# A change to a kernel

A Trainium2 kernel in raw Bass. Each change is traced through the code before it is run; then its result is given, and at the end why.

## The inputs

From the reference program:

~~~python
D_MODEL = 1024
BATCH = 1
SEQ = 512
DEPTH = 1
N_META = 16
CHUNK = 128
PAD_FRONT = CHUNK - N_META
D_MIX = D_MODEL
RET_HEADS = 4
RET_DK = D_MIX // 2 // RET_HEADS
RET_DV = D_MIX // 2 // RET_HEADS
MLSTM_HEADS = 4
MLSTM_DH = D_MIX // 2 // MLSTM_HEADS
CONV_K = 5
N_EXPERTS = 16
EC_CAPACITY = 2
D_FF = 128 * ((8 * D_MODEL // 3 + 127) // 128)
ROPE_BASE = 10000.0
EPS = 1e-6
NEG = -1e30
RET_QK = RET_HEADS * RET_DK
RET_V = RET_HEADS * RET_DV
ML_W = MLSTM_HEADS * MLSTM_DH
N_GATES = 4 * MLSTM_HEADS
PROJ_SIZES = (RET_QK, RET_QK, RET_V, RET_V, ML_W, ML_W, ML_W, ML_W, N_GATES)
PROJ_COLS = sum(PROJ_SIZES)
SPLIT_AT = tuple(int(s) for s in np.cumsum(PROJ_SIZES)[:-1])
N_MEM = 256
SSD_D_INNER = D_MODEL
SSD_HEAD_DIM = 64
SSD_HEADS = SSD_D_INNER // SSD_HEAD_DIM
SSD_GROUPS = 4
SSD_HEADS_PER_GROUP = SSD_HEADS // SSD_GROUPS
SSD_STATE = 128
SSD_CONV = 4
SSD_CHUNK = 128
SSD_CONV_DIM = SSD_D_INNER + 2 * SSD_GROUPS * SSD_STATE
DIL_HEADS_PER_GROUP = 4
def setup_inputs(seed=0):
    out = dict(first_inputs(seed))
    for name, value in second_inputs(seed + 1).items():
        if name != "x":
            out[name + "_2"] = value
    return out
def setup_inputs(seed=0):
    import zlib
    import numpy as np
    out = dict(_drawn_inputs(seed))
    spreads = {}
    factors = {'conv_b': 3.337,
     'dil_q_norm_w_2': 6.268,
     'dil_k_norm_w_2': 6.015,
     'mem_norm_w_2': 5.351,
     'mem_q_norm_w_2': 7.268,
     'mem_k_norm_w_2': 5.875,
     'ssd_conv_b_2': 8.0,
     'ssd_d_2': 8.0,
     'ssd_norm_w_2': 5.457,
     'norm_ffn_w_2': 3.942}
    for name, (base, spread) in spreads.items():
        noise = np.random.default_rng([zlib.crc32(name.encode()), seed]).standard_normal(out[name].shape)
        drawn = base * np.exp(spread * noise) if base else spread * noise
        out[name] = jnp.asarray(drawn.astype(out[name].dtype))
    for name, factor in factors.items():
        out[name] = (out[name] * factor).astype(out[name].dtype)
    return out
~~~

## The kernel

This version passes the check below. Parts that the changes do not touch are left out, as marked.

~~~python
from contextlib import ExitStack, contextmanager
import concourse.bass as bass
from concourse import mybir
ALU = mybir.AluOpType
ACT = mybir.ActivationFunctionType
F32 = mybir.dt.float32
I32 = mybir.dt.int32
U32 = mybir.dt.uint32
F32R = mybir.dt.float32r
AX_X = mybir.AxisListType.X
P = 128
D = 1024
KD = D // P
SEQ = 512
# ... lines 15 to 17 left out
EPS = 1e-6
NEG = -1e30
NT = SEQ // P
X_TILES = [(i, P, META + P * i) for i in range(NT)]
META_TILE = (NT, META, 0)
ALL_TILES = X_TILES + [META_TILE]
BY_POSITION = [META_TILE] + X_TILES
HEADS = 4
# ... lines 26 to 41 left out
class Stage:
# ... lines 43 to 49 left out
    def sb(self, name, shape, dt=F32, side="left"):
        return self.stack.enter_context(self.nc.sbuf_tensor(f"{self.name}_{name}", shape, dt, side=side,
                                                            align_bytes=MATMUL_ALIGN if dt == F32R else 32))
    def ps(self, name, shape, dt=F32):
        return self.stack.enter_context(self.nc.psum_tensor(f"{self.name}_{name}", shape, dt))
    def sem(self, name):
        return self.nc.alloc_semaphore(f"{self.name}_{name}")
# ... lines 57 to 61 left out
    before = nc.snapshot_sems()
    yield
    free_semaphores(nc, before)
class InOrder:
    def __init__(self, eng, sem):
        self.eng, self.sem, self.n = eng, sem, 0
    def issue(self, ins):
        self.n += 1
        ins.then_inc(self.sem, 1)
    def settle(self):
        self.eng.wait_ge(self.sem, self.n)
    def __call__(self, ins):
        self.issue(ins)
        self.settle()
def load(nc, name, pairs):
    with Stage(nc, name) as st:
        landed = st.sem("landed")
        with nc.Block() as block:
            @block.sync
            def _(sp):
                for dst, src in pairs:
                    sp.dma_start(dst, src).then_inc(landed, 16)
                sp.wait_ge(landed, 16 * len(pairs))
def normalise(nc, name, x, tiles, gain_col, ident, xT, gain_row=None, kept=None, feed=None, prime=False, loads=(), late_loads=(),
              ahead=None, tile_product=None, gain_in=None, tile_loads=None, side_loads=()):
# ... lines 87 to 89 left out
        ssq = st.sb("ssq", [P, n_tiles])
# ... lines 91 to 93 left out
        scaled = st.sb("scaled", [P, 2, D]) if kept is None else None
        gained = st.sb("gained", [P, 2, KD, P]) if split and kept is None else None
        turned = st.ps("turned", [P, 2, D])
        x_in = [st.sem(f"x_in{n}") for n in range(n_tiles if tile_loads else 0)]
        gain_done, high_done = st.sem("gain_done"), st.sem("high_done")
        cleared, squared, inverted, rooted = (st.sem(s) for s in ("cleared", "squared", "inverted", "rooted"))
        scale_done, turn_done, evac_done = st.sem("scale_done"), st.sem("turn_done"), st.sem("evac_done")
        dve_order, loaded, late_in, side_in = (st.sem(s) for s in ("dve_order", "loaded", "late_in", "side_in"))
        def turned_of(n):
            return turned[:, n % 2, :].rearrange("p (k c) -> p k c", k=KD)[:, :, 0:tiles[n][1]]
# ... lines 104 to 182 left out
                def apply_gain(n):
                    rows = tiles[n][1]
                    if n == 0 and side_loads:
                        dve.wait_ge(side_in, 16 * len(side_loads))
                    dve.wait_ge(turn_done, n + 1)
                    if n >= 2 and split:
                        dve.wait_ge(evac_done, n - 1)
                    gain = gain_col.unsqueeze(2).broadcast_to([P, KD, rows])
                    dve.tensor_tensor(to_split(n), turned_of(n), gain, ALU.mult).then_inc(gain_done, 1)
# ... lines 192 to 215 left out
                def _(pool):
                    feed.pool(pool)
# ... lines 218 to 268 left out
        self.col, self.rows, self.parts, self.tokens, self.after = col, rows, parts, tokens, after
# ... lines 270 to 273 left out
def added_chunks(w, source, x, tiles):
    return [(w[:, :, n * 256:(n + 1) * 256], source, token_jobs(
        tiles, 256, lambda nc, i, r, ps, n=n: nc.vector.tensor_tensor(
# ... lines 277 to 284 left out
def project(nc, name, chunks, wide=256, k_max=KD):
# ... lines 286 to 290 left out
    for _, job in jobs:
# ... lines 292 to 295 left out
        high = st.sb("high", [P, 2, k_max, wide], F32R)
        low = st.sb("low", [P, 2, k_max, wide], F32R)
# ... lines 298 to 312 left out
            def _(sp):
                for c, (w, _, _) in enumerate(chunks):
                    if c >= 2:
                        sp.wait_ge(low_done, c - 1)
                    sp.dma_start(slot_of(raw, c), w).then_inc(raw_in[c % 2], 16)
# ... lines 318 to 358 left out
            def _(act):
                def split(c):
                    act.wait_ge(raw_in[c % 2], 16 * (c // 2 + 1))
                    act.copy(slot_of(high, c), slot_of(raw, c)).then_inc(high_done, 1)
                split_and_take_out(act, "act", split)
            @block.vector
            def _(dve):
                def split(c):
                    dve.wait_ge(high_done, c + 1)
                    dve.tensor_tensor(slot_of(low, c), slot_of(raw, c), slot_of(high, c).bitcast(F32),
                                      ALU.subtract).then_inc(low_done, 1)
                split_and_take_out(dve, "dve", split)
SIDES = 3
class Feed:
    def __init__(self, nc, st, name, chunks, banks=3, wide=256, k_max=KD, pause=(), lead=0, side=(NT, 256),
                 dve_first=False, ring=None, primed=False, offset=0, kept=None):
        self.nc, self.chunks, self.banks, self.dve_first = nc, chunks, banks, dve_first
        self.jobs = [(c, job) for c, (_, _, js, *_) in enumerate(chunks) for job in js]
        self.first, self.last = {}, {}
        for n, (c, _) in enumerate(self.jobs):
# ... lines 379 to 382 left out
        for n, (_, job) in enumerate(self.jobs):
# ... lines 384 to 388 left out
        self.lag = banks - 1
# ... lines 390 to 392 left out
        self.n_chunks, self.ticks = len(chunks), self.when[-1] + banks + 3
        self.begin = self.end = 0
        self.at = {"pe": 0, "act": 0, "dve": 0, "pool": 0, "sp": 0}
# ... lines 396 to 402 left out
        self.raw, self.high, self.low = ring
# ... lines 404 to 428 left out
    def allot(self, ticks):
        assert all(a == self.end for a in self.at.values()), self.at
        self.begin, self.end = self.end, min(self.end + ticks, self.ticks)
    def allot_to(self, tick):
        self.allot(max(0, tick + self.lead - self.end))
    def run_to(self, tick, extra=None, first=None):
        self.run(max(0, tick + self.lead - self.end), extra, first=first)
# ... lines 436 to 438 left out
        self.at[engine] = max(self.at[engine], stop)
# ... lines 440 to 445 left out
        kp, nk, cols = self.chunks[c][0].shape
# ... lines 447 to 460 left out
    def sp(self, sp, r=0, rounds=1):
# ... lines 462 to 556 left out
    def dve(self, dve, r=0, rounds=1):
        for t in self.share("dve", r, rounds):
            self.take_out(dve, "dve", self.job_at.get(t - self.lag))
            self.follow(dve, "dve", t)
# ... lines 561 to 565 left out
    def pool(self, pool, r=0, rounds=1):
        for t in self.share("pool", r, rounds):
            for c in range(1 if self.primed else 0, self.splits()):
                if t == self.split_tick(c) and not (c == 0 and self.dve_first):
                    owner, at = self.chunk(c)
                    pool.wait_ge(owner.high_done, at + 1)
                    pool.tensor_tensor(owner.slot_of(owner.low, at), owner.slot_of(owner.raw, at),
                                       owner.slot_of(owner.high, at).bitcast(F32), ALU.subtract
                                       ).then_inc(owner.low_done, 1)
    def wait_for(self, engine, n):
        eng, count = self.place[n]
        engine.wait_ge(self.taken[eng], count)
    def run(self, ticks=None, extra=None, last=None, first=None):
# ... lines 579 to 581 left out
            def _(sp):
                if extra is not None:
                    extra(sp)
                self.sp(sp)
                if last is not None:
                    last(sp)
            @block.scalar
            def _(act):
                self.act(act)
            @block.vector
            def _(dve):
                if first is not None:
                    first(dve)
                self.dve(dve)
            @block.gpsimd
            def _(pool):
                self.pool(pool)
            @block.tensor
            def _(pe):
                self.pe(pe)
    def load(self, name, pairs, ticks, before=None):
        landed = self.nc.alloc_semaphore(name + "_landed")
# ... lines 604 to 611 left out
def split_of(st, name, shape, side="left"):
# ... lines 613 to 618 left out
            def _(act):
                for src, (high, _) in pairs:
                    act.copy(high, src).then_inc(high_done, 1)
            @block.vector
            def _(dve):
                for n, (src, (high, low)) in enumerate(pairs):
                    dve.wait_ge(high_done, n + 1)
                    dve.tensor_tensor(low, src, high.bitcast(F32), ALU.subtract).then_inc(low_done, 1)
                dve.wait_ge(low_done, len(pairs))
# ... lines 628 to 630 left out
    for n, (i, rows, _) in enumerate(tiles):
        order.issue(dve.bn_stats(stats[:rows, h * n_t + n, :], y[:rows, i, part]))
    order.settle()
    for n, (i, rows, _) in enumerate(tiles):
# ... lines 635 to 641 left out
    for n, (i, rows, _) in enumerate(tiles):
# ... lines 643 to 651 left out
    scale = float(P) ** -0.5
# ... lines 653 to 673 left out
        landed, trig_in, rot_half, rotated, abs_done, soft_done, arg_done = (
            st.sem(s) for s in ("landed", "trig_in", "rot_half", "rotated", "abs_done", "soft_done", "arg_done"))
        exp_done, decay_ready, scored, weighted_ready, mix_done, mix_out = (
            st.sem(s) for s in ("exp_done", "decay_ready", "scored", "weighted_ready", "mix_done", "mix_out"))
        var_ready, root_ready, dve_order, act_order = (
            st.sem(s) for s in ("var_ready", "root_ready", "dve_order", "act_order"))
# ... lines 680 to 694 left out
            def _(pool):
                feed.pool(pool)
# ... lines 697 to 829 left out
        turned = st.ps("turned", [P, len(ALL_TILES), 16])
        moved, abs_done, soft_done, rows_done, turn_done, copied, stored, dve_order, act_order = (
            st.sem(s) for s in ("moved", "abs_done", "soft_done", "rows_done", "turn_done", "copied", "stored",
                                "dve_order", "act_order"))
# ... lines 834 to 879 left out
            def _(pool):
                feed.pool(pool)
# ... lines 882 to 893 left out
            def _(sp):
                for g in range(4):
                    sp.dma_start(gates[:, g, :], gates16[g * HEADS:(g + 1) * HEADS, :]).then_inc(moved, 16)
                feed.sp(sp, 0, 2)
                sp.wait_ge(rows_done, 1)
                sp.dma_start(scratch, top[:, :, :]).then_inc(stored, 16)
                feed.sp(sp, 1, 2)
                sp.wait_ge(stored, 16)
def clear(nc, name, aps, value=0.0):
    with Stage(nc, name) as st:
        done = st.sem("done")
        with nc.Block() as block:
            @block.vector
            def _(dve):
                for ap in aps:
                    dve.memset(ap, value).then_inc(done, 1)
                dve.wait_ge(done, len(aps))
def mlstm(nc, io, qk, v1, mo, y, g_col, exp_col, max_dram, feed, mo_last):
    scale = float(P) ** -0.5
# ... lines 913 to 931 left out
        landed, scored, raw_ready, arg_ready, exp_ready, weight_ready, mix_done, mix_out = (
            st.sem(s) for s in ("landed", "scored", "raw_ready", "arg_ready", "exp_ready", "weight_ready",
                                "mix_done", "mix_out"))
        var_ready, root_ready, gn_in, dve_order = (
            st.sem(s) for s in ("var_ready", "root_ready", "gn_in", "dve_order"))
# ... lines 937 to 964 left out
            def _(pool):
                feed.pool(pool)
# ... lines 967 to 1118 left out
def turn_rows(nc, name, x, tiles, ident, xT, k_tiles=KD, feed=None):
    split = isinstance(xT, tuple)
    with Stage(nc, name) as st:
        turned = st.ps("turned", [P, 2, D])
        turn_done, high_done, taken = st.sem("turn_done"), st.sem("high_done"), st.sem("taken")
        def turned_of(n):
            return turned[:, n % 2, 0:k_tiles * P].rearrange("p (k c) -> p k c", k=k_tiles)[:, :, 0:tiles[n][1]]
# ... lines 1126 to 1141 left out
            def _(act):
                for n in range(len(tiles)):
                    if split:
                        act.wait_ge(turn_done, n + 1)
                        act.copy(part(xT[0], n), turned_of(n)).then_inc(high_done, 1)
                    if feed is not None:
                        feed.act(act, n, len(tiles))
# ... lines 1149 to 1162 left out
                def _(pool):
                    feed.pool(pool)
                @block.sync
                def _(sp):
                    feed.sp(sp)
# ... lines 1168 to 1179 left out
        turned = st.ps("turned", [P, 1024])
        taken = st.sem("taken")
        u_stored, h_stored, logits_done, shifted, exp_done, aff_done, turn_done, idx_done, slot_turned = (
            st.sem(s) for s in ("u_stored", "h_stored", "logits_done", "shifted", "exp_done", "aff_done",
                                "turn_done", "idx_done", "slot_turned"))
        dve_order = st.sem("dve_order")
# ... lines 1186 to 1198 left out
            def _(pool):
                for q in range(FF_AHEAD):
                    for half in range(2):
                        pool.wait_ge(ring.high_done, 2 * q + half + 1)
                        ring.make_low(pool, q, half).then_inc(ring.low_done, 1)
# ... lines 1204 to 1253 left out
            def _(act):
                act.wait_ge(shifted, 1)
                act.activation(logits[:, :, :], logits[:, :, :], ACT.Exp).then_inc(exp_done, 1)
                for q in range(FF_RING):
                    act.wait_ge(ring.raw_in[q], 16)
                    for half in range(2):
                        act.copy(ring.half_of(ring.high, q, half), ring.half_of(ring.raw, q, half)
                                 ).then_inc(ring.high_done, 1)
# ... lines 1262 to 1264 left out
FF_BLOCKS = [b for c in range(FF_N) for b in [("gate", c), ("up", c)] + ([("down", c - 2)] if c >= 2 else [])]
# ... lines 1266 to 1277 left out
        self.high = st.sb("expert_high", [P, FF_RING, KD * FF_CHUNK], F32R)
        self.raw_in = [st.sem(f"expert_raw_in{s}") for s in range(FF_RING)]
        self.low = [st.sb(f"expert_low{q}", [P, KD * FF_CHUNK], F32R) for q in range(FF_AHEAD)]
# ... lines 1281 to 1297 left out
    def load(self, sp, e, q):
        kind, c = FF_BLOCKS[q]
        first, width = FF_CHUNKS[c]
        src = self.tensors[kind][bass.ds(e, 1)].squeeze(0)[:, KD * first:KD * (first + width)]
        sp.dma_start(self.slot_of(self.raw, q)[:, 0:KD * width], src).then_inc(self.raw_in[q % FF_RING], 16)
# ... lines 1303 to 1312 left out
    at = {b: q for q, b in enumerate(FF_BLOCKS)}
    block_of, half_of, raw, high, low, raw_in, high_done, low_done = (
        ring.block_of, ring.half_of, ring.raw, ring.high, ring.low, ring.raw_in, ring.high_done, ring.low_done)
# ... lines 1316 to 1336 left out
        silu_done, hidden_done, turn_done, t_high_done, t_low_done, result_out, y_added, result_free = (
            st.sem(s) for s in ("silu_done", "hidden_done", "turn_done", "t_high_done", "t_low_done",
                                "result_out", "y_added", "result_free"))
# ... lines 1340 to 1364 left out
            def _(sp):
                def loads(e, first):
                    for q in range(first, FF_NB):
                        sp.wait_ge(low_done, (e * FF_NB + q) * 2 + 2)
                        ring.load(sp, e, q)
                loads(0, FF_RING + FF_AHEAD)
                with sp.Fori(1, EXPERTS) as e:
                    loads(e, 0)
# ... lines 1373 to 1428 left out
                    def turn(c):
                        s, width = c % 2, FF_CHUNKS[c][1]
                        slot = turn_slot(c)
                        pe.wait_ge(hidden_done, e * FF_N + c + 3)
                        pe.wait_ge(t_low_done, e * FF_N + c + (2 if c in (0, FF_N - 1) else 1))
                        for t in range(width // P):
                            last = pe.transpose(turn_p[:, slot, t * CAP:(t + 1) * CAP],
                                                hidden[:, s, t * P:(t + 1) * P], ident[:CAP, :CAP])
                        last.then_inc(turn_done, 1)
# ... lines 1438 to 1557 left out
def first_block(nc, io, h, h_dram, ident, dbg=None):
# ... lines 1559 to 1563 left out
    with Stage(nc, "b1") as st:
        cols = st.sb("cols", [P, COLS_1_N])
        h_pairs = [(h[:, 0:NT, :], io["x"][0].rearrange("(i p) d -> p i d", p=P)),
                   (h[0:META, NT, :], io["meta_tokens"])]
        def gain(name):
            a, n = COLS_1[name]
            return cols[:, a:a + n]
        gains = Stage(nc, "gains")
        gain_in = gains.sem("gain_in")
        with Stage(nc, "mix") as mx:
            normed = Stage(nc, "normed1")
# ... lines 1575 to 1721 left out
N_MEM = 256
# ... lines 1723 to 1726 left out
SSD_CONV = 4
XBC = D + 2 * SSD_GROUPS * P
XBC_TILES = XBC // P
DIL = ((128, 1), (512, 4), (2048, 16))
DIL_J = 4
DIL_HD = 64
DIL_HEADS = len(DIL) * DIL_J
DIL_W = DIL_HEADS * DIL_HD
MEM_HD = 192
MEM_W = HEADS * MEM_HD
# ... lines 1737 to 1744 left out
PEER_HEADS = 8
# ... lines 1746 to 1748 left out
SEQ_TILES = [(i, P, P * i) for i in range(NT)]
# ... lines 1750 to 1754 left out
def rms_groups(nc, name, xs, groups, width, gain, feed=None):
    n = len(xs)
    with Stage(nc, name) as st:
        squares = st.sb("squares", [P, 2, groups * width])
        ssq = st.sb("ssq", [P, n, groups])
        squared, summed, inverted, rooted, dve_order = (
            st.sem(s) for s in ("squared", "summed", "inverted", "rooted", "dve_order"))
        def grouped(ap):
            return ap.rearrange("p (g w) -> p g w", g=groups)
        with nc.Block() as block:
            @block.scalar
            def _(act):
                for i in range(n):
                    if i >= 2:
                        act.wait_ge(summed, i - 1)
                    act.activation(squares[:, i % 2, :], xs[i], ACT.Square).then_inc(squared, 1)
                if feed is not None:
                    feed.act(act, 0, 3)
                act.wait_ge(inverted, 1)
                act.activation(ssq[:, :, :], ssq[:, :, :], ACT.Sqrt).then_inc(rooted, 1)
# ... lines 1775 to 1777 left out
            def _(dve):
                order = InOrder(dve, dve_order)
                for i in range(n):
                    dve.wait_ge(squared, i + 1)
                    dve.tensor_reduce(ssq[:, i, :], grouped(squares[:, i % 2, :]), AX_X, ALU.add
                                      ).then_inc(summed, 1)
                dve.wait_ge(summed, n)
                order(dve.tensor_scalar(ssq[:, :, :], ssq[:, :, :], 1.0 / width, EPS, ALU.mult, ALU.add))
                dve.reciprocal(ssq[:, :, :], ssq[:, :, :]).then_inc(inverted, 1)
                if feed is not None:
                    feed.dve(dve, 0, 3)
                dve.wait_ge(rooted, 1)
                for i in range(n):
                    x = grouped(xs[i])
                    order(dve.tensor_tensor(x, x, ssq[:, i, :].unsqueeze(2).broadcast_to([P, groups, width]),
                                            ALU.mult))
                    own = gain[i] if isinstance(gain, list) else gain
                    g = (own.unsqueeze(1).broadcast_to([P, groups, width]) if own.shape[1] == width
                         else grouped(own))
                    order(dve.tensor_tensor(x, x, g, ALU.mult))
                if feed is not None:
                    feed.dve(dve, 2, 3)
            if feed is not None:
                @block.tensor
                def _(pe):
                    feed.pe(pe)
                @block.gpsimd
                def _(pool):
                    feed.pool(pool)
# ... lines 1807 to 1812 stand in the diff
        soft = st.sb("soft", [SSD_HEADS, SEQ])
        acum = st.sb("acum", [SSD_HEADS, SEQ])
        ones = st.sb("ones", [SSD_HEADS, SEQ])
        a = st.sb("a", [SSD_HEADS, 1])
        dt_col = st.sb("dt_col", [P, NT, SSD_HEADS])
        small = st.ps("small", [P, NT, 2, SSD_HEADS])
        turned = st.ps("turned", [P, 2, D])
        abs_done, soft_done, a_done, rows_done, cols_turned, x_turned, x_out, stored, dve_order, act_order = (
            st.sem(s) for s in ("abs_done", "soft_done", "a_done", "rows_done", "cols_turned", "x_turned", "x_out",
                                "stored", "dve_order", "act_order"))
        bias, a_log = COLS_2["dt_bias"][0], COLS_2["a_log"][0]
        with nc.Block() as block:
            @block.vector
            def _(dve):
                order = InOrder(dve, dve_order)
                order(dve.memset(ones[:, :], 1.0))
                order(dve.tensor_scalar(dt_raw[:, :], dt_raw[:, :], cols[:SSD_HEADS, bias:bias + 1], None, ALU.add))
# ... lines 1830 to 1832 left out
                order(dve.scalar_tensor_tensor(dt[:, :], dt_raw[:, :], 0.0, soft[:, :], ALU.max, ALU.add))
# ... lines 1834 to 1841 left out
                for i in range(NT):
                    dve.wait_ge(x_turned, i + 1)
                    order(dve.tensor_copy(xs[:, i, :], turned[:, i % 2, :]))
                    dve.sem_inc(x_out, 1)
# ... lines 1846 to 1851 left out
            def _(act):
                order = InOrder(act, act_order)
                act.activation(a[:, :], cols[:SSD_HEADS, a_log:a_log + 1], ACT.Exp).then_inc(a_done, 1)
                act.wait_ge(abs_done, 1)
                order(act.activation(soft[:, :], soft[:, :], ACT.Exp, scale=-1.0))
                act.activation(soft[:, :], soft[:, :], ACT.Ln, bias=1.0).then_inc(soft_done, 1)
                feed.act(act)
            @block.gpsimd
            def _(pool):
                feed.pool(pool)
# ... lines 1862 to 1884 left out
            def _(sp):
                feed.sp(sp, 0, 2)
                sp.wait_ge(rows_done, 1)
                sp.dma_start(scratch, acum[:, :]).then_inc(stored, 16)
                feed.sp(sp, 1, 2)
                sp.wait_ge(stored, 16)
def ssd(nc, io, xbc, acum_dram, acum_col, x_dt, z, y, feed, z_end):
    ring = 2 * SSD_RATIO
    with Stage(nc, "ssd") as st:
# ... lines 1894 to 1900 left out
        landed, scored, raw_ready, arg_ready, exp_ready, weight_ready, mix_done, mix_out, dve_order = (
            st.sem(s) for s in ("landed", "scored", "raw_ready", "arg_ready", "exp_ready", "weight_ready",
                                "mix_done", "mix_out", "dve_order"))
        rows_in = [st.sem("rows_in0"), st.sem("rows_in1")]
        with nc.Block() as block:
            @block.sync
            def _(sp):
# ... lines 1908 to 1914 left out
                sp.dma_start(keep[:, :, :], io["c_keep"]).then_inc(landed, 16)
                sp.dma_start(skip[:, :], io["ssd_d_row"].partition_broadcast(P)).then_inc(landed, 16)
# ... lines 1917 to 1921 left out
                sp.wait_ge(landed, 32)
            @block.gpsimd
            def _(pool):
                feed.pool(pool)
            @block.scalar
            def _(act):
                for p in range(SSD_HEADS):
                    g = p // SSD_RATIO
                    if p % SSD_RATIO == 0:
                        if p:
                            act.wait_ge(weight_ready, NT * p)
                        for n in range(NT):
                            act.wait_ge(scored, g * NT + n + 1)
                            act.copy(raw[:, n, n * P:], scores[:, (g * NT + n) % 2, n * P:]).then_inc(raw_ready, 1)
# ... lines 1936 to 1942 left out
            def _(dve):
                order = InOrder(dve, dve_order)
                dve.wait_ge(landed, 32)
                def exponents(p, n):
# ... lines 1947 to 1952 left out
                    dve.tensor_scalar(arg[:, m % 3, n * P:], xbc[:, p % ring, n * P:], acum_col[:, n, p:p + 1], 0.0,
                                      ALU.subtract, ALU.min).then_inc(arg_ready, 1)
# ... lines 1955 to 1961 left out
                def take_out(p):
                    part = slice(p * SSD_HD, (p + 1) * SSD_HD)
                    dve.wait_ge(mix_done, NT * (p + 1))
                    dve.scalar_tensor_tensor(y[:, :, part], y[:, :, part], skip[:, p:p + 1],
                                             mixed[:, p % 2, 0:NT * SSD_HD].rearrange("p (i e) -> p i e", i=NT),
                                             ALU.mult, ALU.add).then_inc(mix_out, 1)
# ... lines 1968 to 2012 left out
def rope(nc, io, qk, feed):
# ... lines 2014 to 2017 left out
    with Stage(nc, "rope") as st:
# ... lines 2019 to 2025 left out
        landed, reduced, sines, dve_order = (st.sem(s) for s in ("landed", "reduced", "sines", "dve_order"))
        with nc.Block() as block:
            @block.sync
            def _(sp):
                sp.dma_start(pos_i[:, :], io["positions"]).then_inc(landed, 16)
                sp.dma_start(inv[:, :], io["c_inv"].partition_broadcast(P)).then_inc(landed, 16)
                feed.sp(sp)
                sp.wait_ge(landed, 32)
# ... lines 2034 to 2065 left out
            def _(act):
                feed.act(act, 0, 4)
                act.wait_ge(reduced, 1)
                act.activation(rest[:, :, :, :], rest[:, :, :, :], ACT.Sin).then_inc(sines, 1)
                feed.act(act, 3, 4)
            @block.gpsimd
            def _(pool):
                feed.pool(pool)
            @block.tensor
            def _(pe):
                feed.pe(pe)
def attend(nc, name, units, ident, groups, wide, scale, s, pT, feed):
    n_u = len(units)
    rounds = n_u + 2
    with Stage(nc, name) as st:
# ... lines 2081 to 2083 left out
        turned = st.ps("turned", [P, 2, 512])
        mixed = st.ps("mixed", [P, 512])
        scored, masked, peaked, exped, turn_done, turn_out, mix_done, mix_out, dve_order = (
            st.sem(x) for x in ("scored", "masked", "peaked", "exped", "turn_done", "turn_out", "mix_done",
                                "mix_out", "dve_order"))
        with nc.Block() as block:
            @block.tensor
            def _(pe):
# ... lines 2092 to 2099 left out
                def turn(u):
# ... lines 2101 to 2174 left out
            def _(pool):
                feed.pool(pool)
            @block.sync
            def _(sp):
                feed.sp(sp)
# ... lines 2180 to 2206 left out
        dve_order = InOrder(nc.vector, st.sem("best_order"))
# ... lines 2208 to 2230 left out
        feed = Feed(nc, st, "proj_query", [(w_q[:, :, n * 256:(n + 1) * 256], hnT, [job(2 * n), job(2 * n + 1)])
                                           for n in range(PEER_HEADS)], banks=2, lead=1, dve_first=True)
# ... lines 2233 to 2238 left out
DENSE = NT - 1
# ... lines 2240 to 2250 left out
LATE = 2
ROW_RING = 7
# ... lines 2253 to 2402 left out
def peer_experts(nc, io, hn, hnT, h, ident, found, late, table, a_dram, g_dram, h_dram, out):
# ... lines 2404 to 2414 left out
    with Stage(nc, "peer") as st:
# ... lines 2416 to 2479 left out
        with nc.Block() as block:
# ... lines 2481 to 2571 left out
                def turn(i):
                    pe.wait_ge(select.finished, i + 2)
                    if i >= 1:
                        pe.wait_ge(turn_taken, i)
                    for w, src in enumerate((select.picked[:, 0, :, :].rearrange("p h t -> p (h t)"),
                                             select.picked[:, 1, :, :].rearrange("p h t -> p (h t)"),
                                             select.gates[:, (i + 1) % 2, :])):
                        pe.transpose(ps[:, 6, w * P:(w + 1) * P], src, ident[:, :]).then_inc(turn_done, 1)
# ... lines 2580 to 2705 left out
            def _(dve):
                accumulated = 0
                for q in range(PEER_BLOCKS):
# ... lines 2709 to 2724 left out
                    for task in plan[q]:
# ... lines 2726 to 2742 left out
                        elif kind == "dot":
# ... lines 2744 to 2746 left out
                            dve.scalar_tensor_tensor(row, row, 1.0, hn[:, DENSE, :], ALU.mult, ALU.mult,
                                                     accum_out=dots[:, n:n + 1]).then_inc(row_used, 1)
# ... lines 2749 to 2765 left out
def final_norms(nc, io, h_dram, x, others, ident, uT, feed):
    with Stage(nc, "fin") as st:
        gains = st.sb("gains", [P, 2, D])
        squares = st.sb("squares", [P, 2, D])
        scaled = st.sb("scaled", [P, 2, D])
        ssq = st.sb("ssq", [P, 2, NT])
        rstd = st.sb("rstd", [P, 2, NT])
        turned = st.ps("turned", [P, 2, D])
        x_in = [st.sem(f"x_in{i}") for i in range(NT)]
        gain_in = [st.sem(f"gain_in{w}") for w in range(2)]
        others_in, cleared, dve_order = (st.sem(s) for s in ("others_in", "cleared", "dve_order"))
        squared, inverted, rooted, scale_done = ([st.sem(f"{s}{w}") for w in range(2)] for s in (
            "squared", "inverted", "rooted", "scale_done"))
        turn_done, high_done, low_done = (st.sem(s) for s in ("turn_done", "high_done", "low_done"))
        def part(buf, i):
            return buf[:, :, i * P:(i + 1) * P]
        def turned_of(i):
            return turned[:, i % 2, :].rearrange("p (k c) -> p k c", k=KD)
        with nc.Block() as block:
# ... lines 2785 to 2818 left out
            def _(dve):
                order = InOrder(dve, dve_order)
                dve.memset(ssq[:, :, :], 1.0).then_inc(cleared, 1)
                for s in range(NT + 2):
                    for w, i in ((0, s), (1, s - 1)):
                        if 0 <= i < NT:
                            one = ssq[:, w, i:i + 1]
# ... lines 2826 to 2844 left out
            def _(pool):
                feed.pool(pool)
# ... lines 2847 to 2857 left out
def second_block(nc, io, x, h_dram, ident, out, dbg=None):
# ... lines 2859 to 2864 left out
    x_dram = nc.dram_tensor("scratch_x", [P, NT, D], F32).ap()
    qkv_dram = nc.dram_tensor("scratch_qkv", [NT, P, 3 * DIL_W], F32).ap()
    with Stage(nc, "b2") as st:
        cols = st.sb("cols", [P, COLS_2_N])
        def gain(name):
            a, n = COLS_2[name]
            return cols[:, a:a + n]
        with Stage(nc, "branches") as br:
            normed = Stage(nc, "normed")
# ... lines 2874 to 2918 left out
            def added(n, i, rows, col):
                cols = slice(n * 256, (n + 1) * 256)
                def emit(nc, ps):
                    nc.vector.wait_ge(x_back, 16)
# ... lines 2923 to 2929 left out
            mem_tiles = [(i, P, P * i) for i in range(N_MEM // P)]
            w_kv = io["w_mem_kv_2"][0].rearrange("(k p) c -> p k c", p=P)
            w_o = io["w_out_2"][0].rearrange("(k p) c -> p k c", p=P)
            dil_end = KD
            mkv_end = dil_end + 2 * (2 * MEM_W // 256)
# ... lines 2935 to 2944 left out
            with Stage(nc, "ssdbuf") as s1:
# ... lines 2946 to 2951 left out
                conv_done, silu_done, x_stored = s1.sem("conv_done"), s1.sem("silu_done"), s1.sem("x_stored")
                w0, b0 = COLS_2["conv_w"][0], COLS_2["conv_b"][0]
                def convolved(t):
                    def emit(nc, ps):
# ... lines 2956 to 2958 left out
                        done = SSD_CONV * t
                        for back in range(SSD_CONV):
# ... lines 2961 to 2965 left out
                            else:
                                nc.vector.wait_ge(conv_done, done + back - t)
# ... lines 2968 to 2992 left out
                def store_x(sp):
                    sp.dma_start(x_dram, x[:, 0:NT, :]).then_inc(x_stored, 16)
# ... lines 2995 to 3010 left out
                y_ssd = y
            mq = br.sb("mq", [P, NT, MEM_W])
            dilS = split_of(br, "dilS", [P, dil_k, SEQ])
            with Stage(nc, "dilbuf") as s1:
                qkv = s1.sb("qkv", [P, NT, 3 * DIL_W])
                y = x[:, NT, :].rearrange("p (i c) -> p i c", i=NT)
                q_gain = s1.sb("q_gain", [P, DIL_HD])
                k_gain = s1.sb("k_gain", [P, DIL_HD])
# ... lines 3019 to 3049 left out
                spare = [qkv[:, r, 0:2 * DIL_W].rearrange("p (g w) -> p g w", g=len(DIL)) for r in range(NT)]
                feed.allot(20)
                attend(nc, "dil", units, ident, len(DIL), SEQ, float(DIL_HD) ** -0.5, spare[0:2], spare[2:4], feed)
                feed.run()
                if dbg: dbg("y_dil", y[:, :, :])
                turn_rows(nc, "turn_dil", y, SEQ_TILES, ident, dilS, dil_k)
            free_semaphores(nc, branch_sems)
            normed.stack.close()
            with own_semaphores(nc), Stage(nc, "merge") as s1:
                ssd_side = Stage(nc, "ssdside")
                ssdS = split_of(ssd_side, "ssdS", [P, KD, SEQ], side="right")
                mkv = s1.sb("mkv", [P, N_MEM // P, 2 * MEM_W])
                merged = s1.sb("merged", [P, KD, SEQ])
                q_gain = s1.sb("q_gain", [P, MEM_HD])
                k_gain = s1.sb("k_gain", [P, MEM_HD])
                gated, merged_high, merged_low = (s1.sem(s) for s in ("gated", "merged_high", "merged_low"))
                x_back = s1.sem("x_back")
                mem_side = Stage(nc, "memside")
                mem = mem_side.sb("mem", [P, N_MEM // P, D], side="right")
# ... lines 3069 to 3095 stand in the diff
                        b = min(end, (a // P + 1) * P)
                        yield a // P, a % P, b - a
                        a = b
                y = mq
                units = [([[(mqT[a:a + n, t, i * P:(i + 1) * P], mkT[a:a + n, t, :]) for t, a, n in pieces_of(hd)]],
                          N_MEM, None,
                          (lambda g, n, hd=hd: mkv[:, n, MEM_W + hd * MEM_HD:MEM_W + (hd + 1) * MEM_HD]),
                          y[:, i, hd * MEM_HD:(hd + 1) * MEM_HD]) for i in range(NT) for hd in range(HEADS)]
                spare = [mkv[:, r % 2, r // 2 * N_MEM:(r // 2 + 1) * N_MEM].unsqueeze(1) for r in range(4)]
                feed.allot_to(ssd_end)
                attend(nc, "mem", units, ident, 1, N_MEM, float(MEM_HD) ** -0.5, spare[0:2], spare[2:4], feed)
                if dbg: dbg("y_mem", y[:, :, :])
                turn_rows(nc, "turn_mem", y, SEQ_TILES, ident, memS, mem_k)
                ssd_side.stack.close()
                out_side = Stage(nc, "outside")
                source["merged"] = split_of(out_side, "outS", [P, KD, SEQ], side="right")
# ... lines 3112 to 3114 left out
        with Stage(nc, "peerbuf") as s1:
            hn = s1.sb("hn", [P, NT, D])
            hnT = split_of(s1, "hnT", [P, KD, SEQ])
# ... lines 3118 to 3198 left out
def kernel(**inputs):
# ... lines 3200 to 3209 left out
    done = run_bass_kernel_spmd(nc, [arrays], core_ids=[0])
    return done.results[0]["result"]
~~~

## The check

Each version is built for the chip and then run in the instruction-level simulator with its race detector on. The run must end, and the outputs must be finite and agree with the reference within bounds. A version can fail by a data race, a semaphore race, a deadlock, NaN or inf, wrong values, a read of memory that it has not written, or a refusal by the build. The simulator fills memory that was never written with NaN and refuses most reads of bytes that still belong to an earlier tile.

## Change 1, to the kernel above

~~~diff
--- before.py
+++ after.py
@@ -1807,6 +1807,217 @@
                 @block.sync
                 def _(sp):
                     feed.sp(sp)
+def memory_path(nc, feed, ticks, ident, mem, mem_gain, mem_uT, mkv, mq, y_ssd, ssdS, mqT, mkT, q_gain, k_gain, loads, x_reload):
+    n_mem = N_MEM // P
+    first_mem, first_q, first_k = NT, NT + n_mem, 2 * NT + n_mem
+    wide = MEM_W // P
+    flat = mkv[:, :, :].rearrange("p a b -> p (a b)")
+    scaled = [flat[:, i * D:(i + 1) * D] for i in range(n_mem)]
+    gained = [flat[:, 2 * D:3 * D].rearrange("p (k c) -> p k c", k=KD),
+              flat[:, 0:D].rearrange("p (k c) -> p k c", k=KD)]
+    spare = [flat[:, 2 * D:3 * D], flat[:, D:2 * D]]
+    with Stage(nc, "mpath") as st:
+        mem_ssq = st.sb("mem_ssq", [P, n_mem])
+        mem_inv = st.sb("mem_inv", [P, n_mem])
+        mem_rstd = st.sb("mem_rstd", [P, n_mem])
+        q_ssq = st.sb("q_ssq", [P, NT, HEADS])
+        k_ssq = st.sb("k_ssq", [P, n_mem, HEADS])
+        turned = st.ps("turned", [P, 2, D])
+        mem_in, row_in = st.sem("mem_in"), st.sem("row_in")
+        turn_done, slot_free, ssd_high = st.sem("turn_done"), st.sem("slot_free"), st.sem("ssd_high")
+        cleared, mem_squared, mem_inverted, mem_rooted, mem_scaled, mem_high, mem_low = (
+            st.sem("mem_" + x) for x in ("cleared", "squared", "inverted", "rooted", "scaled", "high", "low"))
+        q_squared, q_summed, q_inverted, q_rooted, q_normed = (
+            st.sem("q_" + x) for x in ("squared", "summed", "inverted", "rooted", "normed"))
+        k_squared, k_summed, k_inverted, k_rooted, k_normed = (
+            st.sem("k_" + x) for x in ("squared", "summed", "inverted", "rooted", "normed"))
+        dve_order = st.sem("dve_order")
+        def turned_of(m, k_tiles):
+            return turned[:, m % 2, 0:k_tiles * P].rearrange("p (k c) -> p k c", k=k_tiles)
+        def grouped(ap):
+            return ap.rearrange("p (g w) -> p g w", g=HEADS)
+        def cols(i):
+            return slice(i * P, (i + 1) * P)
+        with nc.Block() as block:
+            @block.sync
+            def _(sp):
+                for dst, at in loads[:1]:
+                    sp.dma_start(dst, at).then_inc(mem_in, 16)
+                for dst, at in loads[1:]:
+                    sp.dma_start(dst, at).then_inc(row_in, 16)
+                for t in range(7):
+                    feed.sp(sp, t, ticks)
+                sp.wait_ge(turn_done, NT)
+                dst, at, landed = x_reload
+                sp.dma_start(dst, at).then_inc(landed, 16)
+                feed.sp(sp, ticks - 1, ticks)
+            @block.gpsimd
+            def _(pool):
+                feed.pool(pool)
+            @block.tensor
+            def _(pe):
+                def turn(m, x, k_tiles):
+                    if m >= 2:
+                        pe.wait_ge(slot_free, m - 1)
+                    for k in range(k_tiles):
+                        last = pe.transpose(turned[:, m % 2, k * P:(k + 1) * P], x[:, k * P:(k + 1) * P], ident[:, :])
+                    last.then_inc(turn_done, 1)
+                feed.pe(pe, 0, ticks)
+                turn(0, y_ssd[:, 0, :], KD)
+                turn(1, y_ssd[:, 1, :], KD)
+                feed.pe(pe, 1, ticks)
+                turn(2, y_ssd[:, 2, :], KD)
+                turn(3, y_ssd[:, 3, :], KD)
+                feed.pe(pe, 2, ticks)
+                pe.wait_ge(mem_scaled, 1)
+                turn(first_mem, scaled[0], KD)
+                feed.pe(pe, 3, ticks)
+                pe.wait_ge(mem_scaled, 2)
+                turn(first_mem + 1, scaled[1], KD)
+                for t in range(4, 8):
+                    feed.pe(pe, t, ticks)
+                pe.wait_ge(mem_low, n_mem)
+                feed.pe(pe, 8, ticks)
+                for i in range(NT):
+                    pe.wait_ge(q_normed, i + 1)
+                    turn(first_q + i, mq[:, i, :], wide)
+                    feed.pe(pe, 9 + i, ticks)
+                for t in range(9 + NT, 18):
+                    feed.pe(pe, t, ticks)
+                for i in range(n_mem):
+                    pe.wait_ge(k_normed, i + 1)
+                    turn(first_k + i, mkv[:, i, 0:MEM_W], wide)
+                    feed.pe(pe, 18 + i, ticks)
+                feed.pe(pe, ticks - 1, ticks)
+            @block.scalar
+            def _(act):
+                def ssd_rows(i):
+                    act.wait_ge(turn_done, i + 1)
+                    act.copy(ssdS[0][:, :, cols(i)], turned_of(i, KD)).then_inc(ssd_high, 1)
+                def mem_scale(i):
+                    act.wait_ge(mem_inverted, i + 1)
+                    act.activation(mem_rstd[:, i:i + 1], mem_inv[:, i:i + 1], ACT.Sqrt).then_inc(mem_rooted, 1)
+                    act.wait_ge(mem_rooted, i + 1)
+                    act.wait_ge(mem_squared, n_mem)
+                    act.activation(scaled[i], mem[:, i, :], ACT.Copy, scale=mem_rstd[:, i:i + 1]
+                                   ).then_inc(mem_scaled, 1)
+                def mem_rows(i):
+                    act.wait_ge(slot_free, first_mem + i + 1)
+                    act.copy(mem_uT[0][:, :, cols(i)], gained[i]).then_inc(mem_high, 1)
+                feed.act(act, 0, ticks)
+                ssd_rows(0)
+                ssd_rows(1)
+                feed.act(act, 1, ticks)
+                ssd_rows(2)
+                ssd_rows(3)
+                feed.act(act, 2, ticks)
+                act.wait_ge(mem_in, 16)
+                act.wait_ge(cleared, 1)
+                for i in range(n_mem):
+                    act.activation(spare[i], mem[:, i, :], ACT.Square, accum_out=mem_ssq[:, i:i + 1]
+                                   ).then_inc(mem_squared, 1)
+                mem_scale(0)
+                mem_scale(1)
+                feed.act(act, 3, ticks)
+                mem_rows(0)
+                mem_rows(1)
+                feed.act(act, 4, ticks)
+                act.wait_ge(mem_scaled, n_mem)
+                for i in range(NT):
+                    if i >= 2:
+                        act.wait_ge(q_summed, i - 1)
+                    act.activation(mem[:, i % 2, 0:MEM_W], mq[:, i, :], ACT.Square).then_inc(q_squared, 1)
+                feed.act(act, 5, ticks)
+                act.wait_ge(q_inverted, 1)
+                act.activation(q_ssq[:, :, :], q_ssq[:, :, :], ACT.Sqrt).then_inc(q_rooted, 1)
+                for t in range(6, 16):
+                    feed.act(act, t, ticks)
+                act.wait_ge(q_summed, NT)
+                feed.wait_for(act, 13)
+                for i in range(n_mem):
+                    act.activation(mem[:, i, 0:MEM_W], mkv[:, i, 0:MEM_W], ACT.Square).then_inc(k_squared, 1)
+                act.wait_ge(k_inverted, 1)
+                act.activation(k_ssq[:, :, :], k_ssq[:, :, :], ACT.Sqrt).then_inc(k_rooted, 1)
+                for t in range(16, ticks):
+                    feed.act(act, t, ticks)
+            @block.vector
+            def _(dve):
+                order = InOrder(dve, dve_order)
+                def ssd_rows(i):
+                    dve.wait_ge(ssd_high, i + 1)
+                    dve.tensor_tensor(ssdS[1][:, :, cols(i)], turned_of(i, KD), ssdS[0][:, :, cols(i)].bitcast(F32),
+                                      ALU.subtract).then_inc(slot_free, 1)
+                def mem_invert(i):
+                    one = mem_ssq[:, i:i + 1]
+                    dve.wait_ge(mem_squared, i + 1)
+                    order(dve.tensor_scalar(one, one, 1.0 / D, EPS, ALU.mult, ALU.add))
+                    dve.reciprocal(mem_inv[:, i:i + 1], one).then_inc(mem_inverted, 1)
+                def apply_gain(i):
+                    dve.wait_ge(turn_done, first_mem + i + 1)
+                    dve.tensor_tensor(gained[i], turned_of(first_mem + i, KD),
+                                      mem_gain.unsqueeze(2).broadcast_to([P, KD, P]), ALU.mult).then_inc(slot_free, 1)
+                def mem_rows(i):
+                    dve.wait_ge(mem_high, i + 1)
+                    dve.tensor_tensor(mem_uT[1][:, :, cols(i)], gained[i], mem_uT[0][:, :, cols(i)].bitcast(F32),
+                                      ALU.subtract).then_inc(mem_low, 1)
+                def summed(ssq, squared, done, n):
+                    for i in range(n):
+                        dve.wait_ge(squared, i + 1)
+                        dve.tensor_reduce(ssq[:, i, :], grouped(mem[:, i % 2, 0:MEM_W]), AX_X, ALU.add
+                                          ).then_inc(done, 1)
+                def inverted(ssq, summed_sem, n, done):
+                    dve.wait_ge(summed_sem, n)
+                    order(dve.tensor_scalar(ssq[:, :, :], ssq[:, :, :], 1.0 / MEM_HD, EPS, ALU.mult, ALU.add))
+                    dve.reciprocal(ssq[:, :, :], ssq[:, :, :]).then_inc(done, 1)
+                def norm(x, root, gain, done):
+                    x = grouped(x)
+                    order(dve.tensor_tensor(x, x, root.unsqueeze(2).broadcast_to([P, HEADS, MEM_HD]), ALU.mult))
+                    dve.tensor_tensor(x, x, gain.unsqueeze(1).broadcast_to([P, HEADS, MEM_HD]), ALU.mult
+                                      ).then_inc(done, 1)
+                def take_turned(m, out):
+                    dve.wait_ge(turn_done, m + 1)
+                    dve.tensor_copy(out, turned_of(m, wide)).then_inc(slot_free, 1)
+                dve.memset(mem_ssq[:, :], 1.0).then_inc(cleared, 1)
+                feed.dve(dve, 0, ticks)
+                ssd_rows(0)
+                ssd_rows(1)
+                feed.dve(dve, 1, ticks)
+                ssd_rows(2)
+                ssd_rows(3)
+                feed.dve(dve, 2, ticks)
+                mem_invert(0)
+                mem_invert(1)
+                apply_gain(0)
+                feed.dve(dve, 3, ticks)
+                apply_gain(1)
+                mem_rows(0)
+                mem_rows(1)
+                feed.dve(dve, 4, ticks)
+                summed(q_ssq, q_squared, q_summed, NT)
+                feed.dve(dve, 5, ticks)
+                inverted(q_ssq, q_summed, NT, q_inverted)
+                dve.wait_ge(q_rooted, 1)
+                dve.wait_ge(row_in, 32)
+                for i in range(NT):
+                    norm(mq[:, i, :], q_ssq[:, i, :], q_gain, q_normed)
+                    feed.dve(dve, 6 + i, ticks)
+                for i in range(NT):
+                    take_turned(first_q + i, mqT[:, :, cols(i)])
+                    feed.dve(dve, 10 + i, ticks)
+                for t in range(10 + NT, 16):
+                    feed.dve(dve, t, ticks)
+                summed(k_ssq, k_squared, k_summed, n_mem)
+                inverted(k_ssq, k_summed, n_mem, k_inverted)
+                feed.dve(dve, 16, ticks)
+                dve.wait_ge(k_rooted, 1)
+                for i in range(n_mem):
+                    norm(mkv[:, i, 0:MEM_W], k_ssq[:, i, :], k_gain, k_normed)
+                feed.dve(dve, 17, ticks)
+                for i in range(n_mem):
+                    take_turned(first_k + i, mkT[:, :, cols(i)])
+                    feed.dve(dve, 18 + i, ticks)
+                for t in range(18 + n_mem, ticks):
+                    feed.dve(dve, t, ticks)
 def ssd_prepare(nc, io, cols, dt_raw, xbc, ident, acum_col, xs, x_dt, scratch, x_stored, feed):
     with Stage(nc, "ssp") as st:
         dt = st.sb("dt", [SSD_HEADS, SEQ])
@@ -3069,27 +3280,17 @@
                 mem_uT = split_of(mem_side, "mem_uT", [P, KD, N_MEM], side="right")
                 feed = merge_feed
                 feed.attach(s1)
-                feed.load("load_mem", [(mem[:, :, :], io["mem_2"][0].rearrange("(i p) d -> p i d", p=P)),
-                                       (q_gain[:, :], io["mem_q_row"].partition_broadcast(P)),
-                                       (k_gain[:, :], io["mem_k_row"].partition_broadcast(P))], 3)
-                feed.allot_to(dil_end)
-                normalise(nc, "norm_mem", mem, mem_tiles, gain("mem_g"), ident, mem_uT, feed=feed)
-                feed.allot(4)
-                turn_rows(nc, "turn_ssd", y_ssd, SEQ_TILES, ident, ssdS, feed=feed)
-                feed.allot(6)
-                rms_groups(nc, "norm_mq", [mq[:, i, :] for i in range(NT)], HEADS, MEM_HD, q_gain[:, :], feed)
                 mqT = s1.sb("mqT", [P, MEM_W // P, SEQ])
-                feed.allot(2)
-                turn_rows(nc, "turn_mq", mq, SEQ_TILES, ident, mqT, MEM_W // P, feed)
-                feed.run_to(mkv_end + feed.lag, lambda sp: sp.dma_start(x[:, 0:NT, :], x_dram).then_inc(x_back, 16))
+                mkT = s1.sb("mkT", [P, MEM_W // P, N_MEM])
+                feed.allot(22)
+                memory_path(nc, feed, 22, ident, mem, gain("mem_g"), mem_uT, mkv, mq, y_ssd, ssdS, mqT, mkT,
+                            q_gain[:, :], k_gain[:, :],
+                            [(mem[:, :, :], io["mem_2"][0].rearrange("(i p) d -> p i d", p=P)),
+                             (q_gain[:, :], io["mem_q_row"].partition_broadcast(P)),
+                             (k_gain[:, :], io["mem_k_row"].partition_broadcast(P))],
+                            (x[:, 0:NT, :], x_dram, x_back))
                 mem_side.stack.close()
-                feed.allot(2)
-                rms_groups(nc, "norm_mk", [mkv[:, i, 0:MEM_W] for i in range(N_MEM // P)], HEADS, MEM_HD,
-                           k_gain[:, :], feed)
-                mkT = s1.sb("mkT", [P, MEM_W // P, N_MEM])
                 memS = source["mem"] = split_of(s1, "memS", [P, mem_k, SEQ])
-                feed.allot(1)
-                turn_rows(nc, "turn_mk", mkv, mem_tiles, ident, mkT, MEM_W // P, feed)
                 def pieces_of(hd):
                     a, end = hd * MEM_HD, (hd + 1) * MEM_HD
                     while a < end:
~~~

### Trace

1. The diff, in order.
 - Hunk 1 adds `memory_path`, one Block over five engines. It touches `mkv` viewed as `flat`, `mem`, `mq`, `y_ssd`, `ssdS`, `mem_uT`, `mqT`, `mkT`, PSUM `turned` [P,2,1024], two banks per slot, and 23 new semaphores.
 - Hunk 2 replaces `load_mem`, `norm_mem`, `turn_ssd`, `norm_mq`, `turn_mq`, the `run_to`, `norm_mk` and `turn_mk` by `feed.allot(22)` and one call. `mkT` is allocated while `mem_side` is open.

2. Tick budget. MEM_W = 768, so `mkv_end` = 8 + 2·(1536//256) = 20. With three banks, `lag` is 2. Job n is taken out at tick n+2, since `take_out` uses `t - self.lag`. The mkv jobs are 8 to 19, and the last is taken out at tick 21, inside 22 ticks. The old call ran to 22 plus `lead`, whose default is 0; the constructor call of `merge_feed` is left out. The counts agree.

3. Aliasing inside `flat` (3072 floats). scaled[0] is 0:1024, scaled[1] is 1024:2048, gained[0] is 2048:3072, gained[1] is 0:1024, spare[0] is 2048:3072, spare[1] is 1024:2048. Does scaled[1] overwrite spare[1] too early? ScalarE runs `act.wait_ge(mem_squared, n_mem)` first, which is 2. Does gained[0] meet the square in spare[0]? VectorE passed `mem_squared` 2 in `mem_invert(1)`. Does gained[1] overwrite scaled[0] under the transpose? `apply_gain(1)` waits `turn_done` 6, after turn 4, the reader of scaled[0]. All three close on these waits.

4. Do feed take-outs into `mkv` hit this scratch? They need matmul 8, and TensorE runs `pe.wait_ge(mem_low, n_mem)` before tick 8. `mem_low` 2 follows `mem_high` 2, so both readers of `gained` are finished. The same wait makes both halves of `mem_uT` ready.

5. The `turned` slots. m runs 0–3 ssd, 4–5 mem, 6–9 q, 10–11 k. `turn(m)` waits `slot_free` m−1. At m=2 the value is 1, given after VectorE read slot 0; that VectorE read itself waited `ssd_high` 1, the ScalarE read. At m=5 the value is 4, at m=6 it is 5 from `apply_gain(0)`, and at m=11 it is 10 from the last q copy. Increments all come from VectorE in this order. ScalarE and VectorE read different banks when on neighbouring m, and the same slot is ordered by `ssd_high`. No bank conflict appears.

6. ssdS before its matmuls. Jobs from 20 on can read it in ticks 20 and 21. TensorE has passed `slot_free` 4 at turn 5, so the low halves and, through `ssd_high`, the high halves are written. The removed block barrier is replaced.

7. `x_reload`. `y_ssd` is read only by turns 0–3. SP waits `turn_done` 4 before `sp.dma_start(dst, at)` into x[:,0:NT,:]. The transpose increments only after its last instruction, and the Trainium skill states that matmuls complete in program order. The added jobs keep their `x_back` wait of 16. SP then calls round 21 of 22; `self.at[engine] = max(...)`, and existing calls such as `feed.act(act, 3, 4)` after round 0, indicate that skipped rounds are caught up.

8. Loads. `mem_in` has one DMA and the wait is 16. `row_in` has two and the wait is 32, the full total, before `q_gain` and later `k_gain`. `mem` is read first after `mem_in`.

9. Statistics. mem_ssq is cleared, ScalarE waits `cleared`, and each column is inverted after its own `mem_squared`. `mem_inv` to `mem_rstd` crosses with `mem_inverted`, then a same-engine wait on `mem_rooted`. q squares reuse mem[:, i%2, 0:768]: trip 0 follows `mem_scaled` 2, trip 2 waits `q_summed` 1, trip 3 waits 2. The k squares wait `q_summed` 4. q_ssq goes reduce, ordered scalar op, reciprocal, `q_inverted`, Sqrt, `q_rooted`. In `norm` the second multiply is behind `order`. Each value has its wait.

10. Deadlock, mem part. TensorE after tick 2 waits `mem_scaled` 1. ScalarE gives it after its tick 2 and VectorE's `mem_invert`, which follow tick 2 without needing TensorE past 2. `apply_gain(0)` stands before VectorE tick 3 and needs turn 4 only. ScalarE `mem_rows(1)` after tick 3 needs turn 5, after TensorE tick 3, which needs job 0's bank, taken at tick 2. No cycle.

11. Deadlock, q and k part. Turn 8 follows TensorE tick 10 and needs `slot_free` 7, given after VectorE tick 9 (job 7). Turn 9, before tick 12, needs 8, after VectorE tick 10. Turn 10 follows TensorE tick 17, whose bank was freed by job 14 at tick 16; both engines reach 16 without needing TensorE past 15. `k_normed` 2 comes before VectorE tick 17. Turn 11 follows TensorE tick 18, needing job 15 taken at 17. `take_turned(11)` follows VectorE tick 18. No cycle; the exact split ticks are left out.

12. K rows. The K columns take three 256-wide chunks times two tiles, jobs 8 to 13. ScalarE finishes tick 15 and runs `feed.wait_for(act, 13)`, then squares mkv[:, i, 0:768]. `wait_for` covers one engine: `engine.wait_ge(self.taken[eng], count)`. If jobs 12 and 13 were taken out by different engines, job 12's write to mkv[:,0] would be uncovered, and the Trainium skill warns that a same-engine read after write also needs a semaphore. If one engine takes all token jobs of `mkv`, the count for 13 covers 8 to 12. The lines filling `place` are left out. The printed token job in `added_chunks` names one engine in its lambda for every tile (`nc.vector.tensor_tensor`), which favours one engine. The question stays the main risk.

13. K later. V jobs 14–19 write columns from 768 up, disjoint from the K rows. `norm` on `mkv` follows `k_rooted`, after the squares; turn 10 follows `k_normed`.

14. Space. Added while `mem_side` is open: mqT 12 KiB, mkT 6 KiB and about 120 bytes. Removed at that moment are `scaled` (8 KiB) and `gained` (8 KiB) of `normalise`, plus unseen scratch. Net growth is at most about 2 KiB; a total cannot be formed. PSUM is 4 banks plus the feed's 3, as before. All new operands are legal: GpSimd only runs the feed's SBUF subtraction, and writes to PSUM come from transposes in F32.

15. Forecast. No certain fault stands on the printed lines. The riskiest new access is ScalarE's square of the K rows, closed by `feed.wait_for(act, 13)` if a single engine takes the K jobs; otherwise it would be a data race. A pass is the more likely result.

Verdict before the run: it passes the check (chance of passing: 64 in 100).

### Result

The version passed the check. It also gave the right result on a Trainium2 chip.

## Why change 1 passed

A near version failed with a data race:

~~~text
RaceCondition: Single-core race (core 0)
READ(merge_mkv) without proper synchronization with prior op WRITE(merge_mkv) which is DVE instruction #1882, but this READ is only synchronized with DVE instructions through #1881.
Prior Instruction I-14068 : DVE TensorTensor wait:S[mpath_turn_done]>=5 out=[dt.float32@merge_mkv_set+2048:[[3072, 128], [1, 1024]]] in=[dt.float32@mpath_turned_set:[[2048, 128], [1, 1024]], dt.float32@b2_cols_set+8:[[98, 128], [1, 8], [0, 128]]] op=AluOpType.mult  update:S[mpath_slot_free]++1
[cut]
~~~

From that version to this one:

~~~diff
--- before.py
+++ after.py
@@ -1826,6 +1826,6 @@
         mem_in, row_in = st.sem("mem_in"), st.sem("row_in")
         turn_done, slot_free, ssd_high = st.sem("turn_done"), st.sem("slot_free"), st.sem("ssd_high")
-        cleared, mem_squared, mem_inverted, mem_rooted, mem_scaled, gain_done, mem_high, mem_low = (
-            st.sem("mem_" + x) for x in ("cleared", "squared", "inverted", "rooted", "scaled", "gain_done", "high", "low"))
+        cleared, mem_squared, mem_inverted, mem_rooted, mem_scaled, mem_high, mem_low = (
+            st.sem("mem_" + x) for x in ("cleared", "squared", "inverted", "rooted", "scaled", "high", "low"))
         q_squared, q_summed, q_inverted, q_rooted, q_normed = (
             st.sem("q_" + x) for x in ("squared", "summed", "inverted", "rooted", "normed"))
@@ -1903,5 +1903,5 @@
                                    ).then_inc(mem_scaled, 1)
                 def mem_rows(i):
-                    act.wait_ge(gain_done, i + 1)
+                    act.wait_ge(slot_free, first_mem + i + 1)
                     act.copy(mem_uT[0][:, :, cols(i)], gained[i]).then_inc(mem_high, 1)
                 feed.act(act, 0, ticks)
@@ -1934,4 +1934,5 @@
                     feed.act(act, t, ticks)
                 act.wait_ge(q_summed, NT)
+                feed.wait_for(act, 13)
                 for i in range(n_mem):
                     act.activation(mem[:, i, 0:MEM_W], mkv[:, i, 0:MEM_W], ACT.Square).then_inc(k_squared, 1)
@@ -1956,5 +1957,4 @@
                     dve.tensor_tensor(gained[i], turned_of(first_mem + i, KD),
                                       mem_gain.unsqueeze(2).broadcast_to([P, KD, P]), ALU.mult).then_inc(slot_free, 1)
-                    dve.sem_inc(gain_done, 1)
                 def mem_rows(i):
                     dve.wait_ge(mem_high, i + 1)
~~~

The easiest place to break is the handover of `gained[i]` from VectorE to ScalarE. VectorE writes it in `apply_gain`, and that `tensor_tensor` itself carries `.then_inc(slot_free, 1)`. Four SSD increments come first, so the two gain writes bring `slot_free` to 5 and 6. ScalarE waits for exactly those values in `act.wait_ge(slot_free, first_mem + i + 1)` before `act.copy(mem_uT[0][:, :, cols(i)], gained[i])`.

The near version waited on `gain_done`, raised by a separate `dve.sem_inc(gain_done, 1)` behind the write. Its message names DVE #1882 as the unsynchronised write: `turn_done>=5`, offset 2048, 1024 floats, update of `mpath_slot_free`. That is `apply_gain(0)` into `gained[0]`. The reader's instruction is cut. The first reader of `gained[0]` in the code is the ScalarE copy. The square of mkv[:, 1, 0:768] also reads part of that range, but it stands behind `act.wait_ge(q_summed, NT)`, which later VectorE instructions raise, so it does not fit the message. "Only synchronized with DVE instructions through #1881" fits an increment that does not stand for completion of the write.

The deciding rule comes from the Trainium skill's PSUM page: the increment belongs on the producing engine instruction, because a sequencer-only one can fire while that instruction is in flight.

This version also adds `feed.wait_for(act, 13)`, which orders the K squares behind the feed's take-outs. The near version lacked that line too, but the message reports a different write, so what its absence alone would cause is not shown.

The trace in hindsight. The forecast was right. Steps 3 and 4 close the overlaps inside `flat` and the reuse after `mem_low`, but no step quotes `act.wait_ge(slot_free, first_mem + i + 1)`, the line that orders ScalarE's read of `gained[i]`. The trace therefore closed the real risk only in part and ranked the K squares as riskiest. Step 12 rested on the unprinted `place` lines and inferred the engine from another job's lambda; steps 2 and 14 took three feed banks from the default; step 7 guessed that skipped rounds are caught up; step 11 left the split ticks open. The pass settles these doubts for this program as far as the check sees: no race on the K columns, no deadlock, and enough space.

To carry over. When separate blocks are merged into one, check for each cross-engine scratch handover that the reader waits on an increment that stands for completion of the write, such as one attached to the writing instruction, not on a separate `sem_inc` after it with neither a wait on that write nor a drain between them, and that its count includes the earlier increments of the same semaphore.
